# A change to a kernel

A Trainium2 kernel in raw Bass. Each change is traced through the code before it is run; then its result is given, and at the end why.

## The inputs

From the reference program:

~~~python
D_MODEL = 1024
BATCH = 1
SEQ = 2048
DEPTH = 2
DEC_BATCH = 8
DEC_SEQ = 1
PAST_LEN = 2048
PAGE_SIZE = 128
D_MIX = D_MODEL
A_HEADS = 8
A_KV_HEADS = 2
A_HEAD_DIM = 64
A_GROUP = A_HEADS // A_KV_HEADS
A_WIDTH = A_HEADS * A_HEAD_DIM
KV_WIDTH = A_KV_HEADS * A_HEAD_DIM
WINDOW = 128
BLOCK = 128
ROPE_THETA = 10000.0
B_WIDTH = D_MIX // 4
B_HEAD_DIM = 64
B_HEADS = B_WIDTH // B_HEAD_DIM
DECAY_LORA = 32
AAA_LORA = 32
B_SHIFT = 3 * B_WIDTH + DECAY_LORA + AAA_LORA
LNX_EPS = 1e-5 * 8 ** 2
C_WIDTH = D_MIX - A_WIDTH - B_WIDTH
C_BLOCKS = 4
C_BLOCK_DIM = C_WIDTH // C_BLOCKS
CONV_W = 4
LRU_C = 8.0
EPS = 1e-6
IN_SIZES = (A_WIDTH, KV_WIDTH, KV_WIDTH, A_WIDTH, B_SHIFT, B_WIDTH, C_WIDTH, C_WIDTH)
P_IN = sum(IN_SIZES)
IN_OFFSETS = tuple(int(o) for o in np.cumsum(IN_SIZES)[:-1])
B_OFFSETS = (B_WIDTH, 2 * B_WIDTH, 3 * B_WIDTH, 3 * B_WIDTH + DECAY_LORA)
kernel_name = "hymba_swa_rwkv7_rglru_step"
~~~

The reference program's inputs, by name, type and shape:

~~~text
x_prompt: float32 [1, 2048, 1024]
x_sample: float32 [8, 1, 1024]
c_prompt: float32 [1, 1024]
c_sample: float32 [8, 1024]
cache_swa_k: float32 [2, 8, 128, 2, 64]
cache_swa_v: float32 [2, 8, 128, 2, 64]
state_rwkv_shift: float32 [2, 8, 832]
state_rwkv_wkv: float32 [2, 8, 4, 64, 64]
state_lru_conv: float32 [2, 8, 3, 256]
state_lru_h: float32 [2, 8, 256]
norm_pre: float32 [2, 1024]
norm_post: float32 [2, 1024]
w_mod: float32 [2, 1024, 3072]
b_mod: float32 [2, 3072]
w_in: float32 [2, 1024, 2880]
w_out: float32 [2, 1024, 1024]
attn_sinks: float32 [2, 8]
rwkv_mu: float32 [2, 832]
rwkv_w0: float32 [2, 256]
rwkv_w_up: float32 [2, 32, 256]
rwkv_a0: float32 [2, 256]
rwkv_a_up: float32 [2, 32, 256]
rwkv_k_k: float32 [2, 256]
rwkv_k_a: float32 [2, 256]
rwkv_r_k: float32 [2, 4, 64]
rwkv_lnx_w: float32 [2, 256]
rwkv_lnx_b: float32 [2, 256]
lru_conv_w: float32 [2, 4, 256]
lru_conv_b: float32 [2, 256]
lru_gate_a_w: float32 [2, 4, 64, 64]
lru_gate_a_b: float32 [2, 256]
lru_gate_x_w: float32 [2, 4, 64, 64]
lru_gate_x_b: float32 [2, 256]
lru_lambda: float32 [2, 256]
~~~

## The kernel

This version passes the check below. Parts that the changes do not touch are left out, as marked.

~~~python
from contextlib import ExitStack
import numpy as np
import concourse.bass as bass
from concourse import mybir
ALU = mybir.AluOpType
ACT = mybir.ActivationFunctionType
F32 = mybir.dt.float32
BF16 = mybir.dt.bfloat16
AX_X = mybir.AxisListType.X
P = 128
D = 1024
KC = D // P
SEQ = 2048
NT = SEQ // P
DEPTH = 2
B = 8
HD = 64
HALF = HD // 2
HEADS = 8
KV = 2
CH = 64
NCH = P // CH
PAIRS = 2
U = PAIRS * NCH
LORA = 32
SHIFT = 832
PAST = 2048
SCALE = HD ** -0.5
EPS = 1e-6
# ... lines 30 to 34 left out
PIN = 2880
C_R, C_K, C_V, C_WA, C_KA, C_VA, C_XC, C_Q, C_GB, C_GC, C_GA = (
    0, 256, 512, 768, 832, 960, 1088, 1344, 1856, 2112, 2368)
COLUMNS_IN = {C_VA: 1728, C_XC: 1472, C_Q: 960}
PRM = {}
# ... lines 40 to 49 left out
DCST = {}
for _name, _n in (("perm", 128), ("stack", 64), ("rowb", 8), ("cos", 1), ("sin", 1)):
    DCST[_name] = (sum(n for _, n in DCST.values()), _n)
NDCST = sum(n for _, n in DCST.values())
def DONE(n):
    return n + 2
# ... lines 56 to 70 left out
def over(ap, axis, count):
    v = ap.unsqueeze(axis)
    shape = list(v.shape)
    shape[axis] = count
# ... lines 75 to 98 left out
def AT(step, l):
    steps = next(x for x in (PE_STEPS, ACT_STEPS, DVE_STEPS) if step in x)
    return l * len(steps) + steps.index(step) + 1
DCHUNKS = [(128 * j, 128) for j in range(6)] + [(C_WA, 64), (C_KA, 128)] + [(C_Q + 128 * j, 128) for j in range(4)] + \
    [(C_XC, 128), (C_XC + 128, 128), (C_VA, 128), (C_GB, 128), (C_GB + 128, 128), (C_GC, 128), (C_GC + 128, 128)] + \
    [(C_GA + 128 * j, 128) for j in range(4)]
DGROUPS = ((C_R, 512, (0, 1, 2, 3)), (C_V, 448, (4, 5, 6, 7)), (C_Q, 512, (8, 9, 10, 11)), (C_VA, 384, (14, 12, 13)),
           (C_GB, 512, (15, 16, 17, 18)), (C_GA, 512, (19, 20, 21, 22)))
MODG = 3 * D // 512
MROW, MFOLD = (1, 2, 4, 6, 8, 10), (3, 5, 7, 9, 11, 12)
CG = 32
# ... lines 110 to 112 left out
HEADG = 2 * D // 512
ROWS = HEADG + len(DGROUPS) + 2
# ... lines 115 to 118 left out
def program(nc, d):
    with ExitStack() as ctx:
        def sb(name, shape, dt=F32):
            return ctx.enter_context(nc.sbuf_tensor(name, shape, dt))
        def sem(name):
            return ctx.enter_context(nc.semaphore(name))
        Win = sb("w_in", [P, KC, PIN])
# ... lines 126 to 142 left out
        hT = sb("hT", [P, KC, 2, P])
        stA = sb("stA", [P, 512])
        stBC = sb("stBC", [P, 2, 4, P])
        qk = sb("qk", [P, 640])
        rope = sb("rope", [P, 64])
        pB = sb("pB", [P, 7, P + 1])
        xs = sb("xs", [P, 7, P])
# ... lines 150 to 156 stand in the diff
        W1 = sb("W1", [P, 4, 256])
        W2 = sb("W2", [P, 4, 256])
# ... lines 159 to 163 left out
        Q = sb("Q", [P, U, CH])
        RH = sb("RH", [P, PAIRS, HD])
        Ub = sb("Ub", [P, PAIRS, HD])
        S = sb("S", [P, 2, PAIRS, HD])
# ... lines 168 to 170 left out
        Sp = sb("sp", [P, 2, PAIRS, HD])
# ... lines 172 to 175 left out
        xsT = sb("xsT", [P, KC, B])
# ... lines 177 to 186 left out
        stB = stBC[:, 0].rearrange("p c t -> p (c t)")
        qT = stA[:, :].rearrange("p (c t) -> p c t", c=4)
# ... lines 189 to 198 stand in the diff
        smp = {k: sem("d_" + k) for k in SAMPLE_SEMS}
        L = {k: sem("l_" + k) for k in (
            "const", "prm", "win", "win_rk", "win_wka", "win_v", "win_gb", "wout", "wmod0", "wmod1", "wmod2", "wmod3", "wmod4", "wmod5", "mod_mm", "modT_mm", "row_mm", "row_out", "act_head", "mod_act", "x2_in", "mod_out", "gpc", "gp_mm", "g0_mm", "g0_out",
# ... lines 202 to 221 stand in the diff
        dq1, dq2, dkk, dyv, dbv = (view(2 * B) for _ in range(5))
        Vc = RB[:, :].rearrange("p (b c) -> p b c", b=B)
# ... lines 224 to 236 stand in the diff
        ysp = yT[:, 4:6, :].rearrange("p a t -> p (a t)").rearrange("p (k b) -> p k b", b=CG)
        ys = ysp[:, :, 0:B]
        PTd = yT[:, 1, 0:64]
        Pnd = yT[:, 2, 0:64]
        Vnd = yT[:, 3, :]
# ... lines 242 to 248 stand in the diff
        flat = lambda v: v.rearrange("p (k c) -> p k c", c=P)
        wnext = [flat(xa[:, :]), hT[:, :, 0, :], flat(RA[:, 0:1024]), flat(KB[:, :, :].rearrange("p a b -> p (a b)")),
                 hT[:, :, 1, :], flat(RB[:, :])]
        hrow = [qk[:, 0:512], stA[:, :]]
        wlate = wmod[0:3] + [hT[:, :, 1, :]] + wmod[4:6]
        junk2 = stBC[:, :, :, :].rearrange("p a c t -> p (a c) t")
        x2 = KB[:, :, :].rearrange("p a b -> p (a b)")
        wmod_in = [L["wmod%d" % b] for b in range(NWM)]
        def par(l, name, rows=P):
            o, n = PRM[name]
            return prm[0:rows, l, o:o + n]
        def con(name):
            o, n = CST[name]
            return cst[:, o:o + n]
# ... lines 263 to 275 stand in the diff
        def _(sp):
            sp.sem_inc(L["y_out"], 16)
            sp.sem_inc(L["state"], 16)
            sp.dma_start(cT[:, :, :], d["cT"]).then_inc(L["c_in"], 16)
            def load_w_mod(l, q):
                if q >= NWM:
                    sp.wait_ge(L["mod_mm"], l * 24 + (q - NWM + 1))
                sp.dma_start(wmod[q % NWM], d["w_mod"][l, q]).then_inc(wmod_in[q % NWM], 16)
            def load_late(first, end):
                for i in range(first, end):
                    b = LATE[i % 6]
                    sp.wait_ge(L["mod_mm"], 4 * HEADG + max(i - 5, 0))
                    if b == 3:
                        sp.wait_ge(L["modT_mm"], 1)
                    sp.dma_start(wlate[b], d["w_mod"][0, 4 * HEADG + i]).then_inc(wmod_in[b], 16)
            def load_w_in(l):
                for name, col, width in WIN_PIECES:
                    c = COLUMNS_IN[col] if col in COLUMNS_IN else col
                    sp.dma_start(Win[:, :, col:col + width], d["w_in"][l][:, :, c:c + width]).then_inc(L[name], 16)
# ... lines 295 to 301 left out
            sp.dma_start(qk[:, 0:384], d["masks"]).then_inc(L["const"], 16)
            for l in range(DEPTH):
                src = d["x_prompt"] if l == 0 else d["x_mid"]
                dst = d["y_prompt"] if l == DEPTH - 1 else d["x_mid"]
                def rows(x, i):
                    return x[bass.ds(i * P, P), :]
                def load_x(i):
                    sp.dma_start(xa[:, :], rows(src, i)).then_inc(L["x_in"], 16)
# ... lines 310 to 312 left out
                def residual_and_store(i, n):
                    sp.wait_ge(s["y_mm"], DONE(n))
                    sp.dma_start(xr, rows(src, i)).then_inc(L["xr_in"], 16)
                    sp.wait_ge(s["o_ready"], DONE(n))
                    sp.dma_start(rows(dst, i), ob).then_inc(L["y_out"], 16)
                def load_next(q):
                    if q >= NWM:
                        sp.wait_ge(L["mod_mm"], 24 + (q - NWM + 1))
# ... lines 321 to 326 stand in the diff
                    load_x(0)
                    load_rope(0, 0)
                    load_x2(rows(src, 1))
                    sp.dma_start(xsT[:, :, :], d["x_s"]).then_inc(smp["x_s"], 16)
# ... lines 331 to 343 left out
                if mixed:
# ... lines 345 to 351 left out
                    sp.wait_ge(s["y_mm"], DONE(m))
                    sp.dma_start(xr, rows(src, m)).then_inc(L["xr_in"], 16)
                    load_next(3)
                    sp.wait_ge(s["gbc_mm"], DONE(m))
# ... lines 356 to 380 stand in the diff
                sp.wait_ge(smp["dve"], AT("u", l))
                sp.wait_ge(smp["dve"], AT("qrows", l))
                sp.dma_start(d["ko_s"][l], drq[:, 0, :]).then_inc(smp["stored"], 16)
                sp.dma_start(d["vo_s"][l], pj[:, 14, :]).then_inc(smp["stored"], 16)
                sp.dma_start(d["shifto_s"][l], pj[:, 0:7, :]).then_inc(smp["stored"], 16)
                sp.dma_start(d["convo_s"][l], dcnew).then_inc(smp["stored"], 16)
                sp.wait_ge(smp["dve"], AT("s_new", l))
                sp.dma_start(d["wkvo_s"][l], dS).then_inc(smp["stored"], 16)
                sp.wait_ge(smp["dve"], AT("h_new", l))
                sp.dma_start(d["ho_s"][l], dh0).then_inc(smp["stored"], 16)
# ... lines 391 to 394 left out
            sp.dma_start(d["y_s"], xsT[:, :, :]).then_inc(smp["x_s"], 16)
# ... lines 396 to 398 left out
            sp.wait_ge(L["y_out"], DEPTH * NT * 16 + 16)
        @block.tensor
        def _(pe):
# ... lines 402 to 414 left out
            def column_groups(out, lhs, rhs):
                for k in range(KC):
                    c = CG * (k % 4)
                    last = mm(out[c:c + CG, :], lhs[:, k, :], rhs(k), start=k < 4, stop=k >= 4)
                return last
            for l in range(DEPTH):
                def to_channels(buf, row, out, rows, chunks):
                    pe.wait_ge(L["row_out"], row + 1)
                    for start, width, column in chunks:
                        last = mm(out[0:width, column:column + rows], buf[:, start:start + width],
                                  fold[:, 0:rows], start=True, stop=True)
                    return last
                def mod_channels(g):
                    return to_channels(rowbuf[g % 2], g, M0, 1 + B, [(P * j, P, 9 * (4 * g + j)) for j in range(4)])
                def mod_chunks(*qs):
                    for q in qs:
                        g, j = q // 4, q % 4
                        pe.wait_ge(wmod_in[q % NWM], 64 + (q // NWM + 1) * 16)
                        column_groups(MB[g][:, P * j:P * j + P], cnext, lambda k: wnext[q % NWM][:, k, :])\
                            .then_inc(L["mod_mm"], 1)
# ... lines 435 to 440 left out
                mixed = l < DEPTH - 1
                if l == 0:
                    pe.wait_ge(L["padded"], 1)
                    pe.wait_ge(L["layer_end"], 1)
                    for q in range(4 * HEADG):
                        pe.wait_ge(wmod_in[q % NWM], (q // NWM + 1) * 16)
                        g, j = q // 4, q % 4
                        column_groups((G0, G1)[g % 2][:, P * j:P * j + P], cpad, lambda k: wmod[q % NWM][:, k, :])\
                            .then_inc(L["mod_mm"], 1)
                        if j == 3 and g > 0:
                            mod_channels(g - 1)
                    mod_channels(HEADG - 1).then_inc(L["modT_mm"], 1)
                    pe.wait_ge(L["const"], 32)
                def late_chunks(g):
                    for j in range(4):
# ... lines 456 to 458 left out
                        column_groups((M5, M4)[g][:, P * j:P * j + P], cpad, lambda k: wlate[b][:, k, :])\
                            .then_inc(L["mod_mm"], 1)
                def late_folds():
                    for g in range(2):
                        pe.wait_ge(L["mod_act"], 2)
                        for j in range(4):
# ... lines 465 to 470 stand in the diff
                        last = mm(GP[l][k // 4][:, P * (k % 4):P * (k % 4) + P],
                                  gpc[:, k, 0:1].to_broadcast([P, P]), ident, start=True, stop=True)
# ... lines 473 to 484 left out
                def fill_rk(m, H):
                    pe.wait_ge(s["hT_hi"], DONE(m))
                    pe.wait_ge(s["gbc_out"], BEFORE(m))
# ... lines 488 to 516 left out
                def tile(n, b, ahead, next2):
                    H, Hn = hT[:, :, b, :], hT[:, :, 1 - b, :]
                    def filler(i):
                        j, c = i // 2, 256 * (i // 2 % 2)
                        col = (C_GB if b else C_GA) + P * j
# ... lines 522 to 592 left out
                    for u in range(U):
                        last = T(M3[:, P * u:P * u + P], BK[:, u, :, :])
                    last.then_inc(s["btT_mm"], 1)
                    pe.wait_ge(s["gates_ready"], DONE(n))
                    pe.wait_ge(s["q_init"], DONE(n))
# ... lines 598 to 608 stand in the diff
                    last.then_inc(s["qT_mm"], 1)
                    multiply(3)
# ... lines 611 to 621 left out
                    scores(0, M3, M4).then_inc(s["s0_mm"], 1)
# ... lines 623 to 691 left out
                    probs(0, M3, M4).then_inc(s["pT0_mm"], 1)
                    solve(1)
                    pe.wait_ge(s["pn1"], DONE(n))
                    probs(1, M0, M1).then_inc(s["pT1_mm"], 1)
                    next_state(1)
                    outputs(1).then_inc(s["y_mm"], 1)
# ... lines 698 to 704 left out
                    values(1).then_inc(s["pv_mm"], 1)
                    if ahead:
                        fill_rk(n + 1, Hn)
# ... lines 708 to 714 stand in the diff
                        last = T(M3[:, P * p:P * p + P], ytm[:, NCH * p:NCH * p + NCH, :])
                    last.then_inc(s["ynT_mm"], 1)
                    if ahead:
# ... lines 718 to 725 stand in the diff
                    pe.wait_ge(s["yB_ready"], DONE(n))
                    def project(h, o):
                        for k in range(KC):
# ... lines 729 to 731 left out
                    pe.wait_ge(L["wout"], (l + 1) * 16)
                    project(0, M5).then_inc(s["o0_mm"], 1)
# ... lines 734 to 757 stand in the diff
                if l == 0:
# ... lines 759 to 788 left out
                tile(l * NT + NT - 2, 0, True, False)
# ... lines 790 to 807 stand in the diff
                for k in range(2):
                    for r, o in zip((slice(0, LORA), slice(LORA, 2 * LORA)), (M0, M1)):
# ... lines 810 to 812 left out
                mm(M2[:, 0:16], ones, dq1[:, :], start=True, stop=True).then_inc(smp["pe"], 1)
                pe.wait_ge(smp["dve"], AT("u", l))
                for c in range(2):
                    for r, o in zip(half, (M3, G1)):
# ... lines 817 to 823 stand in the diff
                              dx[half[r], 4 + u // 8, u % 8:u % 8 + 1].to_broadcast([HD, HD]), dcon("stack")[half[r], :],
# ... lines 825 to 827 left out
                mm(M5[:, 64:80], ones, dq2[:, :], start=True, stop=True).then_inc(smp["pe"], 1)
# ... lines 829 to 831 left out
                pe.wait_ge(smp["kv_in"], (l + 1) * 96)
# ... lines 833 to 849 left out
                mm(M0[:, 0:16], ones, dyv[:, :], start=True, stop=True).then_inc(smp["pe"], 1)
                pe.wait_ge(smp["dve"], AT("ysq", l))
                mm(M0[:, 16:32], ones, dq1[:, :], start=True, stop=True).then_inc(smp["pe"], 1)
# ... lines 853 to 855 left out
                T(M5[:, 0:64], Pd[0:64, 0:P], 64).then_inc(smp["pe"], 1)
# ... lines 857 to 863 left out
                for h in range(2):
# ... lines 865 to 871 stand in the diff
                pe.wait_ge(smp["dve"], AT("osq", l))
                for k in range(KC):
                    last = mm(M4[:, 0:B], one, dsq[:, k, :], start=k == 0, stop=k == KC - 1)
# ... lines 875 to 878 left out
        def _(act):
# ... lines 880 to 883 left out
            def load_small(l):
                for i in range(2):
                    act.dma_start(lora[LORA * i:LORA * i + LORA, :], d["lora"][l, LORA * i:LORA * i + LORA,
                                                                              2 * P * i:2 * P * i + 2 * P]).then_inc(L["prm"], 16)
                o, width = PRM["gxb"]
                for i, r in enumerate(half):
                    for w in range(2):
                        c = CH * (w if i == 0 else 1 - w)
                        act.dma_start(gatew[r, :, c:c + CH], d["gatew"][l, r, 2 * w:2 * w + 2, r]).then_inc(L["prm"], 16)
                    act.dma_start(gxs[half[1 - i], :], d["prm"][l, r, o:o + width]).then_inc(L["prm"], 16)
# ... lines 894 to 907 left out
            for l in range(DEPTH):
                def x_square(m, junk, i):
                    if i == 1:
                        act.wait_ge(L["x2_in"], (l + 1) * 16)
                    else:
                        act.wait_ge(L["x_in"], (m + 1 - l if i == 0 else m - l) * 16)
                    A(junk, (x2 if i == 1 else xa[:, :]).rearrange("p (k t) -> p k t", k=KC), ACT.Square, accum_out=small[:, 0:1])\
                        .then_inc(s["x_squared"], 1)
# ... lines 916 to 968 left out
                mixed = l < DEPTH - 1
# ... lines 970 to 976 left out
                def tile(n, b, ahead, next2):
# ... lines 978 to 1016 left out
                    act.wait_ge(L["y_out"], n * 16 + 16)
# ... lines 1018 to 1023 left out
                    A(la2, laa, ACT.Square).then_inc(s["lru_exps"], 1)
                    power(3)
                    act.wait_ge(s["qT_mm"], DONE(n))
                    A(kT[:, P:2 * P], M3[:, 0:P], ACT.Copy)
# ... lines 1028 to 1033 stand in the diff
                    if b == 0:
                        last = A(stBC[:, :, 0:2, :], first, ACT.Copy)
# ... lines 1036 to 1042 left out
                    def exps(j, neg, done):
                        act.wait_ge(neg, DONE(n))
                        A(small[:, 40 + 4 * j:44 + 4 * j], small[:, 32 + 4 * j:36 + 4 * j], ACT.Exp)
                        for k in range(4):
                            last = A(Pm[:, j, k, :], Pm[:, j, k, :], ACT.Exp,
                                     bias=small[:, 16 + 4 * j + k:17 + 4 * j + k], scale=SCALE,
                                     accum_out=small[:, 24 + 4 * j + k:25 + 4 * j + k])
# ... lines 1050 to 1074 left out
                    if b == 0:
                        A(stBC[:, 0, 2:4, :], second[:, 0], ACT.Silu).then_inc(s["ga_out"], 1)
# ... lines 1077 to 1081 left out
                    last.then_inc(s["gbc_out"], 1)
                    if next2:
                        act.wait_ge(s["pv_mm"], DONE(n))
# ... lines 1085 to 1091 left out
                    fused = mixed and not ahead
                    if fused:
                        mod_row(0)
# ... lines 1095 to 1111 stand in the diff
                        mod_row(4)
# ... lines 1113 to 1116 left out
                if l == 0:
# ... lines 1118 to 1122 left out
                    for k in range(DEPTH):
                        act.wait_ge(L["sp1"], k + 1)
                        A(spc[:, k, 1, :], spc[:, k, 0, :], ACT.Exp, scale=-1.0).then_inc(L["sp2"], 1)
                        act.wait_ge(L["sp1"], k + 1)
                        act.wait_ge(L["sp3"], 2 * k + 1)
                        A(spc[:, k, 5, :], spc[:, k, 2, :], ACT.Ln).then_inc(L["sp2"], 1)
                copy_rk(l * NT)
                x_square(l * NT + 1, junk2, 1)
                copy_wka(l * NT)
                copy_v(l * NT)
                def late_row(g):
                    act.wait_ge(L["mod_mm"], 20 + 4 * g)
                    A(hrow[g], (M5, M4)[g][:, :], ACT.Copy).then_inc(L["mod_act"], 1)
# ... lines 1136 to 1146 left out
                act.wait_ge(s["o_ready"], DONE(l * NT + NT - 1))
# ... lines 1148 to 1150 left out
                act.wait_ge(smp["dve"], AT("proj", l))
                A(dsg[:, :, :], pj[:, 15:23, :], ACT.Silu).then_inc(smp["act"], 1)
                act.wait_ge(smp["dve"], AT("xs", l))
# ... lines 1154 to 1180 left out
                A(Pd[0:64, :], M1[0:64, 0:P + 1], ACT.Exp, bias=dm[0:64, 2:3], scale=SCALE,
                  accum_out=dm[0:64, 4:5]).then_inc(smp["act"], 1)
# ... lines 1183 to 1197 left out
        def _(pool):
            for name in POOL_SEMS:
                pool.sem_inc(s[name], TILE_STEPS.get(name, 1))
            tt, ts = nc.gpsimd.tensor_tensor, nc.gpsimd.tensor_scalar
# ... lines 1202 to 1254 left out
        def _(dve):
            for name in DVE_SEMS:
                dve.sem_inc(s[name], TILE_STEPS.get(name, 1))
            tt, stt, ts = nc.vector.tensor_tensor, nc.vector.scalar_tensor_tensor, nc.vector.tensor_scalar
            cp, red, rcp, ms = nc.vector.tensor_copy, nc.vector.tensor_reduce, nc.vector.reciprocal, nc.vector.memset
# ... lines 1260 to 1300 left out
            for l in range(DEPTH):
# ... lines 1302 to 1312 left out
                if l == 0:
                    for k in range(DEPTH):
# ... lines 1315 to 1332 left out
                        ts(spc[:, k, 9, :], spc[:, k, 8, :], -LRU_C, None, ALU.mult).then_inc(L["sp3"], 1)
# ... lines 1334 to 1341 left out
                mixed = l < DEPTH - 1
                dl.start(l)
# ... lines 1344 to 1359 stand in the diff
                v3 = lambda t: t.rearrange("p (c t) -> p c t", c=2)
                v4 = lambda t: t.rearrange("p (u c) -> p u c", c=CH)
                def token_shift(m):
# ... lines 1363 to 1369 left out
                    tt(xs[0:64, 6, :], xs[0:64, 6, :], pB[0:64, 6, 1:P + 1], ALU.add).then_inc(s["xs_ready"], 1)
                    dve.wait_ge(s["xs_ready"], DONE(m))
                    cp(pB[:, :, 0:1], pB[:, :, P:P + 1]).then_inc(s["carried"], 1)
                    dve.wait_ge(s["y_mm"], BEFORE(m))
# ... lines 1374 to 1377 left out
                    front(nc.vector.tensor_tensor_scan(cum, con("reset"), sgw, 0.0, ALU.mult, ALU.add))
# ... lines 1379 to 1395 left out
                def tile(n, b, ahead, next2):
# ... lines 1397 to 1413 left out
                        link(last)
# ... lines 1415 to 1420 stand in the diff
                    gram = [m[:, :].rearrange("p (u w c) -> p u w c", w=2, c=CH) for m in (M3, M4)]
                    for r, m in zip(half, gram):
                        stt(NW[r, 0], m[lower, :, 0, :], -1.0, over(con("mst")[lower, :], 1, U), ALU.mult, ALU.mult)
# ... lines 1424 to 1429 left out
                    tt(Q[:, :, :], NW[:, 0], over(eye[:, :], 1, U), ALU.add).then_inc(s["q_init"], 1)
# ... lines 1431 to 1461 left out
                    link(tt(qk[:, :].rearrange("p (h f) -> p h f", f=HALF),
# ... lines 1463 to 1468 stand in the diff
                    stt(lth, la2, 1.0, lth, ALU.add, ALU.mult).then_inc(s["lru_t"], 1)
# ... lines 1470 to 1516 left out
                    for c in range(2):
                        last = nc.vector.tensor_tensor_scan(lh[:, c, :], laa[:, c, :], la2[:, c, :], hcar[:, c:c + 1],
# ... lines 1519 to 1524 stand in the diff
                    maxima(1, 0, M0, M1)
                    link(maxima(1, 1, M0, M1))
# ... lines 1527 to 1532 left out
                    cp(PT[:, 1, :, :], M4[:, :].rearrange("p (k q) -> p k q", k=4)).then_inc(s["pT0_dve"], 1)
                    dve.wait_ge(s["pT1_mm"], DONE(n))
                    dve.wait_ge(s["pv0_mm"], DONE(n))
                    cp(PT[:, 1, :, :], M1[:, :].rearrange("p (k q) -> p k q", k=4)).then_inc(s["pT1_dve"], 1)
# ... lines 1537 to 1558 left out
                    cp(mk[:, 0:P], mkprev[:, 1, :]).then_inc(s["window_moved"], 1)
                    dve.wait_ge(s["gbc_out"], DONE(n))
                    tt(yT[:, 6:8, :], yT[:, 6:8, :], lh[:, :, :], ALU.mult).then_inc(s["yC_ready"], 1)
# ... lines 1562 to 1575 left out
                    tt(yT[:, 4:6, :], yT[:, 4:6, :], yb[:, :].rearrange("p (c t) -> p c t", c=2), ALU.mult)\
                        .then_inc(s["yB_ready"], 1)
                    if ahead:
# ... lines 1579 to 1585 stand in the diff
                    dve.wait_ge(L["xr_in"], (n + 1) * 16)
                    tt(ob, ob, xr, ALU.add).then_inc(s["o_ready"], 1)
# ... lines 1588 to 1594 left out
                cp(stBC[:, 0], M4[:, :].rearrange("p (c t) -> p c t", c=4)).then_inc(L["g0_out"], 1)
# ... lines 1596 to 1599 left out
                    tile(l * NT + 2 * i + 1, 1, True, True)
                tile(l * NT + NT - 2, 0, True, False)
# ... lines 1602 to 1616 stand in the diff
                cw, cb = par(l, "cw"), par(l, "cb")
                dl(tt(du[:, :, :], pj[:, 12:14, :], over(cw[:, 6:8], 2, B), ALU.mult))
# ... lines 1619 to 1702 left out
                if mixed:
                    dve.wait_ge(L["mod_act"], 3 + MFOLD[5])
                    modulation(l + 1)
                    cleared(l + 1)
                dve.wait_ge(smp["pe"], AT("pv_mm", l))
# ... lines 1708 to 1711 left out
                signal(last, "ys")
                if mixed:
# ... lines 1714 to 1720 stand in the diff
                dve.wait_ge(smp["pe"], AT("ossq_mm", l))
                signal(ts(dr1[:, :], M4[:, 0:B], 1.0 / D, EPS, ALU.mult, ALU.add), "oms")
# ... lines 1723 to 1728 left out
                tt(xsT[:, :, :], xsT[:, :, :], dh[:, :, :], ALU.add).then_inc(L["layer_end"], 1)
                dve.wait_ge(L["layer_end"], l + 2)
def _lay_out(inp):
# ... lines 1732 to 1783 left out
    reset = np.tile((np.arange(256) % CH != 0).astype(f), (P, 1))
# ... lines 1785 to 1798 left out
    a["dcst"] = np.concatenate([perm, np.tile(np.eye(HD, dtype=f), (2, 1)), rowb, cos[PAST, i % HALF][:, None],
# ... lines 1800 to 1806 left out
def kernel(**inputs):
# ... lines 1808 to 1813 left out
    d["x_mid"] = nc.dram_tensor("x_mid", (SEQ, D), F32, kind="Internal").ap()
# ... lines 1815 to 1834 left out
~~~

## The check

Each version is built for the chip and then run in the instruction-level simulator with its race detector on. The run must end, and the outputs must be finite and agree with the reference within bounds. A version can fail by a data race, a semaphore race, a deadlock, NaN or inf, wrong values, a read of memory that it has not written, or a refusal by the build. The simulator fills memory that was never written with NaN and refuses most reads of bytes that still belong to an earlier tile.

## Change 1, to the kernel above

~~~diff
--- before.py
+++ after.py
@@ -150,7 +150,7 @@
         yT = sb("yT", [P, KC, P])
         kT = sb("kT", [P, 2 * P])
         Vt = sb("Vt", [P, 2, P])
-        RA = sb("RA", [P, 2048])
+        RA = sb("RA", [P, 2056])
         RB = sb("RB", [P, 1024])
         small = sb("small", [P, 64])
         tw = sb("tw", [2 * LORA, P])
@@ -189,10 +189,10 @@
         G24 = G[:, 0, :].rearrange("p (u w c) -> p u w c", u=U, w=2)
         G3T = G[:, 1, 0:256].rearrange("p (u c) -> p u c", c=CH)
         xr = G[:, 0:2, :].rearrange("p a b -> p (a b)")
-        ob = RA[:, 1024:2048]
+        ob = RA[:, 1032:2056]
         lu, lgr, lgi, lth, laa, la2 = (RA[:, 256 * k:256 * k + 256].rearrange("p (c t) -> p c t", c=2)
                                            for k in range(6))
-        Pm = RA[:, :].rearrange("p (j s k) -> p j s k", j=2, k=256)
+        Pm = RA[:, 0:2048].rearrange("p (j s k) -> p j s k", j=2, k=256)
         PT = RB[:, :].rearrange("p (f s q) -> p f s q", f=2, q=P)
         rot = RB[:, 0:640]
         s = {k: sem("s_" + k) for k in TILE_SEMS + list(TILE_STEPS)}
@@ -202,20 +202,16 @@
             "gp_out", "sp1", "sp2", "sp3", "settled", "padded", "state", "x_in", "rope_in", "xr_in", "y_out",
             "dve_t", "c_in", "dve_x", "pool_t", "pool_x", "pool_w", "act_t", "dve_l", "zeros", "layer_end", "dve_d")}
         at = [0]
+        work = stBC[:, 1].rearrange("p c t -> p (c t)")
         def view(n, *shape):
-            v = RA[:, at[0]:at[0] + n]
+            v = work[:, at[0]:at[0] + n]
             at[0] += n
-            if len(shape) == 2:
-                v = v.rearrange("p (a b) -> p a b", b=shape[1])
-            elif len(shape) == 3:
-                v = v.rearrange("p (a b c) -> p a b c", b=shape[1], c=shape[2])
-            return v
-        KTs = view(B * (P + 1), B, P + 1)
-        dcst = view(NDCST)
-        dshift = view(7 * B, 7, B)
-        dconv = view(6 * B, 2, 3, B)
-        dcnew = view(6 * B, 2, 3, B)
-        dh0 = view(2 * B, 2, B)
+            return v.rearrange("p (a b) -> p a b", b=shape[1]) if shape else v
+        KTs = RA[:, 0:B * (P + 1)].rearrange("p (a b) -> p a b", b=P + 1)
+        dcst = [pB[:, 0, 1:P + 1], pB[:, 1, 1:NDCST - P + 1]]
+        dshift = pB[:, 2, 1:7 * B + 1].rearrange("p (a b) -> p a b", b=B)
+        dconv, dcnew = (pB[:, k, 1:6 * B + 1].rearrange("p (a b c) -> p a b c", b=3, c=B) for k in (3, 4))
+        dh0 = pB[:, 5, 1:2 * B + 1].rearrange("p (a b) -> p a b", b=B)
         pj = view(23 * B, 23, B)
         dx = view(7 * B, 7, B)
         du, dv1, dkr, dkm, da, dw, dgr, dgi, dth, daa = (view(2 * B, 2, B) for _ in range(10))
@@ -224,13 +220,13 @@
         dS = W1[:, :, :].rearrange("p a b -> p (a b)")
         dT1 = W2[:, :, :].rearrange("p a b -> p (a b)")
         dSw = hT[:, 0:4, :, :].rearrange("p k w t -> p (k w t)")
-        dsq = stA[:, 0:64].rearrange("p (c b) -> p c b", b=B)
-        dhp = Q[:, :, :].rearrange("p u c -> p (u c)").rearrange("p (k b) -> p k b", b=CG)
+        dsq = stBC[:, 0, 0, 0:64].rearrange("p (c b) -> p c b", b=B)
+        dhp = stBC[:, 0, 2:4, :].rearrange("p a t -> p (a t)").rearrange("p (k b) -> p k b", b=CG)
         dh = dhp[:, :, 0:B]
         dsg = stA[:, 128:192].rearrange("p (c b) -> p c b", b=B)
         drq = stA[:, 192:232].rearrange("p (c b) -> p c b", b=B)
         dtw = stA[:, 232:240]
-        dr1, dr2, dm = stA[:, 240:248], stA[:, 248:256], stA[:, 256:264]
+        dr1, dr2, dm = stBC[:, 0, 0, 64:72], stBC[:, 0, 0, 72:80], stA[:, 256:264]
         Pd = stA[:, 264:393]
         dg64 = stA[:, 393:457]
         cpad, cnext = (v.rearrange("p a t -> p (a t)").rearrange("p (k b) -> p k b", b=CG) for v in (yT[:, 6:8, :], xs[:, 4:6, :]))
@@ -242,7 +238,7 @@
         kkr = bonv[:, :]
         def dcon(name):
             o, n = DCST[name]
-            return dcst[:, o:o + n]
+            return dcst[0][:, o:o + n] if o < P else dcst[1][:, o - P:o - P + n]
         wmod = [v.rearrange("p (k c) -> p k c", c=P) for v in (
             RA[:, 0:1024], RA[:, 1024:2048], W1[:, :, :].rearrange("p a b -> p (a b)"),
             W2[:, :, :].rearrange("p a b -> p (a b)"), xr, RB[:, :])]
@@ -263,13 +259,14 @@
         ident = con("ident")
         ones = con("ones")
         rowbuf = [hT[:, 2 * b:2 * b + 2, :, :].rearrange("p k w t -> p (k w t)") for b in range(2)]
-        srow = [xs[:, 0:4, :].rearrange("p k t -> p (k t)"), qk[:, 0:512]]
+        srow = [xs[:, 0:4, :].rearrange("p k t -> p (k t)"), stA[:, :]]
+        orow = [srow[0], qk[:, 0:512]]
         mrow = [W1[:, 2 * h:2 * h + 2, :].rearrange("p a b -> p (a b)") for h in range(2)]
         PS = {k: ctx.enter_context(nc.psum_tensor(k, [P, 512], F32))
               for k in ("G0", "G1", "M0", "M1", "M2", "M3", "M4", "M5")}
         G0, G1, M0, M1, M2, M3, M4, M5 = PS["G0"], PS["G1"], PS["M0"], PS["M1"], PS["M2"], PS["M3"], PS["M4"], PS["M5"]
         HB = (M5, M2)
-        MB = (M0, M1, G0, M2, M0, M1)
+        MB = (M4, M2, G1, M3, M2, G1)
         GP = ((M5, M0), (M1, M2))
         block = ctx.enter_context(nc.Block())
         @block.sync
@@ -321,6 +318,14 @@
                     sp.dma_start(wnext[q % NWM], d["w_mod"][1, q]).then_inc(wmod_in[q % NWM], 16)
                 def load_x2(x):
                     sp.dma_start(x2, x).then_inc(L["x2_in"], 16)
+                def load_small(m):
+                    sp.wait_ge(s["carried"], DONE(m))
+                    for buf, x in ((dcst[0], d["dcst"][:, 0:P]), (dcst[1], d["dcst"][:, P:NDCST]), (dshift, d["shift_s"][l]),
+                                   (dconv, d["conv_s"][l]), (dh0, d["h_s"][l])):
+                        sp.dma_start(buf, x).then_inc(smp["in_small"], 16)
+                def load_keys():
+                    for k in range(4):
+                        sp.dma_start(KTs[:, 2 * k:2 * k + 2, 0:P], d["kc"][l][:, 2 * k:2 * k + 2, :]).then_inc(smp["kv_in"], 16)
                 mixed = l < DEPTH - 1
                 if l == 0:
                     sp.wait_ge(L["layer_end"], 1)
@@ -356,25 +361,33 @@
                     load_next(4)
                     sp.wait_ge(s["pv_mm"], DONE(m))
                     load_next(5)
+                    load_small(m)
                     for q in range(NWM, 24):
                         load_next(q)
+                    sp.wait_ge(L["mod_mm"], 48 - 3)
+                    load_keys()
                     sp.wait_ge(s["o_ready"], DONE(m))
                     sp.dma_start(rows(dst, m), ob).then_inc(L["y_out"], 16)
                     sp.wait_ge(L["mod_mm"], 48)
                 else:
-                    residual_and_store(NT - 1, l * NT + NT - 1)
-                sp.wait_ge(L["y_out"], (l + 1) * NT * 16 + 16)
-                for buf, x in ((dcst, d["dcst"]), (dshift, d["shift_s"][l]), (dconv, d["conv_s"][l]), (dh0, d["h_s"][l])):
-                    sp.dma_start(buf, x).then_inc(smp["in_small"], 16)
-                for k in range(4):
-                    sp.dma_start(KTs[:, 2 * k:2 * k + 2, 0:P], d["kc"][l][:, 2 * k:2 * k + 2, :]).then_inc(smp["kv_in"], 16)
-                sp.dma_start(Vc, d["vc"][l]).then_inc(smp["kv_in"], 16)
+                    m = l * NT + NT - 1
+                    load_small(m)
+                    sp.wait_ge(s["y_mm"], DONE(m))
+                    sp.dma_start(xr, rows(src, NT - 1)).then_inc(L["xr_in"], 16)
+                    load_keys()
+                    sp.dma_start(dS, d["wkv_s"][l]).then_inc(smp["kv_in"], 16)
+                    sp.wait_ge(s["pv_mm"], DONE(m))
+                    sp.dma_start(Vc, d["vc"][l]).then_inc(smp["kv_in"], 16)
+                    sp.wait_ge(s["o_ready"], DONE(m))
+                    sp.dma_start(rows(dst, NT - 1), ob).then_inc(L["y_out"], 16)
                 if mixed:
+                    sp.dma_start(Vc, d["vc"][l]).then_inc(smp["kv_in"], 16)
+                    sp.wait_ge(L["modT_mm"], 3 + MODG)
+                    sp.dma_start(dS, d["wkv_s"][l]).then_inc(smp["kv_in"], 16)
+                    sp.wait_ge(L["y_out"], (l + 1) * NT * 16 + 16)
                     load_x2(d["x_mid"][P:2 * P, :])
                     sp.dma_start(xa[:, :], d["x_mid"][0:P, :]).then_inc(L["x_in"], 16)
                     load_rope(0, (l + 1) * NT)
-                    sp.wait_ge(L["modT_mm"], 3 + MODG)
-                sp.dma_start(dS, d["wkv_s"][l]).then_inc(smp["kv_in"], 16)
                 if l < DEPTH - 1:
                     sp.wait_ge(smp["pe"], AT("proj_mm", l))
                     load_w_in(l + 1)
@@ -465,6 +478,13 @@
                             last = mm(M5[:, 36 * g + 9 * j:36 * g + 9 * j + 9], hrow[g][:, P * j:P * j + P], fold[:, 0:1 + B],
                                       start=True, stop=True)
                         last.then_inc(L["modT_mm"], 1)
+                def sample_rows(g):
+                    col, width, _ = DGROUPS[g]
+                    column_groups((M0, M1)[g % 2][:, 0:width], dhp, lambda k: Win[:, k, col:col + width]).then_inc(L["row_mm"], 1)
+                def sample_channels(g):
+                    first, _, chunks = DGROUPS[g]
+                    return to_channels(srow[g % 2], HEADG + l * (ROWS - HEADG) + g, G0, B,
+                                       [(DCHUNKS[j][0] - first, DCHUNKS[j][1], B * j) for j in chunks])
                 def post_gain():
                     pe.wait_ge(L["gpc"], l + 2)
                     for k in range(KC):
@@ -598,11 +618,19 @@
                     multiply(1)
                     squares(2)
                     filler(1)
+                    if not ahead:
+                        pe.wait_ge(smp["dve"], AT("sq", l))
+                        for k in range(KC):
+                            last = mm(M4[:, 0:B], con("reset")[:, 1:2].to_broadcast([P, P]), dsq[:, k, :], start=k == 0,
+                                      stop=k == KC - 1)
+                        last.then_inc(smp["pe"], 1)
                     multiply(2)
                     squares(3)
                     filler(2)
                     pe.wait_ge(s["rope_ready"], DONE(n))
                     pe.wait_ge(s["bt_out"], DONE(n))
+                    if not ahead:
+                        pe.wait_ge(smp["dve"], AT("ms", l))
                     T(M3[:, 0:P], qk[:, 512:640])
                     for k in range(4):
                         last = T(M4[:, P * k:P * k + P], qk[:, P * k:P * k + P])
@@ -708,7 +736,11 @@
                     fused = mixed and not ahead
                     if fused:
                         pe.wait_ge(L["padded"], 2)
-                        mod_chunks(0, 1, 2, 3, 4, 5)
+                        mod_chunks(0, 1, 2, 3)
+                    if not ahead:
+                        pe.wait_ge(smp["dve"], AT("h", l))
+                        sample_rows(0)
+                        sample_rows(1)
                     pe.wait_ge(s["yn_ready"], DONE(n))
                     pe.sem_inc(L["settled"], 1)
                     for p in range(PAIRS):
@@ -718,8 +750,8 @@
                         fill_wka(n + 1, Hn)
                         fill_v(n + 1, Hn)
                     if fused:
-                        mod_chunks(6, 7)
                         mod_fold(0)
+                        mod_chunks(4, 5, 6, 7)
                     pe.wait_ge(s["yC_ready"], DONE(n))
                     pe.wait_ge(s["s_ready"], STEP(n, 2, 2))
                     pe.wait_ge(s["yA_ready"], DONE(n))
@@ -734,24 +766,32 @@
                     if ahead:
                         front(n + 1)
                     else:
-                        pe.wait_ge(smp["dve"], AT("sq", l))
-                        for k in range(KC):
-                            last = mm(M3[:, 0:B], con("reset")[:, 1:2].to_broadcast([P, P]), dsq[:, k, :], start=k == 0,
-                                      stop=k == KC - 1)
-                        last.then_inc(smp["pe"], 1)
+                        pe.wait_ge(s["gbc_out"], DONE(n))
+                        sample_channels(0)
+                        sample_rows(2)
+                        sample_channels(1)
+                        sample_rows(3)
                     if fused:
-                        pe.wait_ge(s["gbc_out"], DONE(n))
                         mod_chunks(8, 9, 10, 11)
                         mod_fold(1)
-                        mod_chunks(12, 13)
+                        pe.wait_ge(L["mod_act"], MFOLD[0])
                     project(1, M4).then_inc(s["o1_mm"], 1)
+                    if not ahead:
+                        sample_channels(2)
+                        sample_rows(4)
+                        sample_channels(3)
+                        sample_rows(5)
                     if fused:
-                        mod_chunks(14, 15)
+                        mod_chunks(12, 13, 14, 15)
                         mod_fold(2)
-                        pe.wait_ge(L["mod_act"], 3 + MFOLD[0])
+                    if not ahead:
+                        sample_channels(4)
+                        sample_channels(5).then_inc(smp["pe"], 1)
+                    if fused:
+                        pe.wait_ge(L["mod_act"], MFOLD[1])
                         mod_chunks(16, 17, 18, 19)
                         mod_fold(3)
-                        pe.wait_ge(L["mod_act"], 3 + MFOLD[1])
+                        pe.wait_ge(L["mod_act"], MFOLD[2])
                         mod_chunks(20, 21, 22, 23)
                         mod_fold(4)
                         mod_fold(5)
@@ -790,18 +830,6 @@
                 tile(l * NT + NT - 1, 1, False, False)
                 one = con("reset")[:, 1:2].to_broadcast([P, P])
                 pe.wait_ge(s["o1_mm"], BEFORE((l + 1) * NT))
-                pe.wait_ge(smp["dve"], AT("h", l))
-                def proj_channels(g):
-                    first, _, chunks = DGROUPS[g]
-                    return to_channels(srow[g % 2], HEADG + l * (ROWS - HEADG) + g, M1, B, [(DCHUNKS[j][0] - first, DCHUNKS[j][1], B * j) for j in chunks])
-                for g, (col, width, _) in enumerate(DGROUPS):
-                    if mixed and g == 1:
-                        pe.wait_ge(L["mod_act"], 3 + MFOLD[5])
-                    column_groups((G1, G0)[g % 2][:, 0:width], dhp, lambda k: Win[:, k, col:col + width])\
-                        .then_inc(L["row_mm"], 1)
-                    if g > 0:
-                        proj_channels(g - 1)
-                proj_channels(len(DGROUPS) - 1).then_inc(smp["pe"], 1)
                 pe.wait_ge(smp["dve"], AT("proj", l))
                 mm(M5[:, 0:5 * B], dcon("perm"), pj[:, 7:12, :], start=True, stop=True).then_inc(smp["pe"], 1)
                 pe.wait_ge(smp["act"], AT("tw", l))
@@ -817,7 +845,7 @@
                         last = mm(o[:, B * c:B * c + B], gatew[r, c, :], du[r, c, :], start=True, stop=True)
                 last.then_inc(smp["pe"], 1)
                 units = [(u + 8 * (r ^ w), r) for w in range(2) for u in range(8) for r in range(2)]
-                pe.wait_ge(smp["in_small"], (l + 1) * 64)
+                pe.wait_ge(smp["in_small"], (l + 1) * 80)
                 pe.wait_ge(smp["dve"], AT("xs", l))
                 for u, r in units:
                     last = mm((M4, G0)[u // 8][half[r], HD * (u % 8):HD * (u % 8) + HD],
@@ -865,7 +893,7 @@
                     column_groups((G0, G1)[h], ysp, lambda k: Wout[:, k, 512 * h:512 * h + 512])\
                         .then_inc(L["row_mm"], 1)
                 for h in range(2):
-                    last = to_channels(srow[h], HEADG + l * (ROWS - HEADG) + len(DGROUPS) + h, M3, B, [(P * j, P, B * (4 * h + j)) for j in range(4)])
+                    last = to_channels(orow[h], HEADG + l * (ROWS - HEADG) + len(DGROUPS) + h, M3, B, [(P * j, P, B * (4 * h + j)) for j in range(4)])
                 last.then_inc(smp["pe"], 1)
                 if mixed:
                     x_lo((l + 1) * NT)
@@ -1028,6 +1056,9 @@
                     A(qT[:, :, :], M4[:, :].rearrange("p (c t) -> p c t", c=4), ACT.Copy).then_inc(s["qT_ready"], 1)
                     act.wait_ge(s["lru_t"], DONE(n))
                     A(lth, lth, ACT.Sqrt).then_inc(s["lru_root"], 1)
+                    if not ahead:
+                        act.wait_ge(smp["dve"], AT("ms", l))
+                        A(dr2[:, :], dr1[:, :], ACT.Sqrt).then_inc(smp["act"], 1)
                     power(4)
                     act.wait_ge(s["ga_mm"], DONE(n))
                     first, second = (o[:, :].rearrange("p (j w t) -> p w j t", j=2, w=2) for o in (G1, G0))
@@ -1095,17 +1126,14 @@
                         mod_row(1)
                         mod_copy(0)
                     act.wait_ge(s["o0_mm"], DONE(n))
-                    A(RB[:, 0:512] if ahead else stB, M5[:, :], ACT.Square, accum_out=small[:, 3:4])
+                    A(RB[:, 0:512] if ahead else qk[:, 0:512], M5[:, :], ACT.Square, accum_out=small[:, 3:4])
                     if ahead:
                         decays(n + 1)
-                    else:
-                        act.wait_ge(smp["dve"], AT("ms", l))
-                        A(dr2[:, :], dr1[:, :], ACT.Sqrt).then_inc(smp["act"], 1)
                     if fused:
                         mod_row(2)
                         mod_copy(1)
                     act.wait_ge(s["o1_mm"], DONE(n))
-                    A(RB[:, 512:1024] if ahead else qk[:, 0:512], M4[:, :], ACT.Square, accum_out=small[:, 4:5]).then_inc(s["o_squared"], 1)
+                    A(RB[:, 512:1024] if ahead else yT[:, 0:4, :].rearrange("p k t -> p (k t)"), M4[:, :], ACT.Square, accum_out=small[:, 4:5]).then_inc(s["o_squared"], 1)
                     if fused:
                         mod_row(3)
                         mod_copy(2)
@@ -1344,16 +1372,16 @@
                 def signal(ins, step):
                     ins.then_inc(smp["dve"], 1)
                     dve.wait_ge(smp["dve"], AT(step, l))
-                def sample_input():
-                    dl(ms(dhp, 0.0))
-                    signal(tt(dsq[:, :, :], xsT[:, :, :], xsT[:, :, :], ALU.mult), "sq")
-                    dve.wait_ge(smp["pe"], AT("ssq_mm", l))
-                    signal(ts(dr1[:, :], M3[:, 0:B], 1.0 / D, EPS, ALU.mult, ALU.add), "ms")
+                def sample_scaled():
                     dve.wait_ge(smp["act"], AT("root", l))
                     dl(rcp(dr2[:, :], dr2[:, :]))
                     dl(tt(dh[:, :, :], xsT[:, :, :], over(dr2[:, :], 1, KC), ALU.mult))
                     dl(tt(dh[:, :, :], dh[:, :, :], gs[:, :, 1:1 + B], ALU.mult))
                     signal(tt(dh[:, :, :], dh[:, :, :], mod[:, 0:8, 1:1 + B], ALU.add), "h")
+                def copy_rows():
+                    for g, (_, width, _) in enumerate(DGROUPS):
+                        dve.wait_ge(L["row_mm"], l * (ROWS - HEADG) + (g + 1))
+                        cp(srow[g % 2][:, 0:width], (M0, M1)[g % 2][:, 0:width]).then_inc(L["row_out"], 1)
                 xsk = xs[:, 2:4, :].rearrange("p c t -> p (c t)")
                 xsr = xs[:, 0:2, :].rearrange("p c t -> p (c t)")
                 xsv = xs[:, 4:6, :].rearrange("p c t -> p (c t)")
@@ -1415,6 +1443,9 @@
                     cp(xcb[:, :, 0:3], xcb[:, :, P:P + 3]).then_inc(s["conv_ready"], 1)
                     dve.wait_ge(s["bonus_mm"], DONE(n))
                     tt(bonv[:, :], G1[:, 0:256], xsv, ALU.mult).then_inc(s["bonus_out"], 1)
+                    if not ahead:
+                        dl(ms(dhp, 0.0))
+                        signal(tt(dsq[:, :, :], xsT[:, :, :], xsT[:, :, :], ALU.mult), "sq")
                     dve.wait_ge(s["o_ready"], BEFORE(n))
                     dve.wait_ge(s["gB_mm"], DONE(n))
                     lower, upper = half
@@ -1463,6 +1494,9 @@
                             qk[:, :].rearrange("p (h f) -> p h f", f=HALF), over(rope[:, 0:32], 1, 20), ALU.mult))
                     tt(q4[:, :, 0, :], q4[:, :, 0, :], r4[:, :, 0, :], ALU.subtract)
                     tt(q4[:, :, 1, :], q4[:, :, 1, :], r4[:, :, 1, :], ALU.add).then_inc(s["rope_ready"], 1)
+                    if not ahead:
+                        dve.wait_ge(smp["pe"], AT("ssq_mm", l))
+                        signal(ts(dr1[:, :], M4[:, 0:B], 1.0 / D, EPS, ALU.mult, ALU.add), "ms")
                     product(2)
                     power_T(3)
                     dve.wait_ge(s["lru_exps"], DONE(n))
@@ -1519,6 +1553,8 @@
                                                             ALU.mult, ALU.add)
                     link(last)
                     cp(hcar[:, :].unsqueeze(2), lh[:, :, P - 1:P])
+                    if not ahead:
+                        sample_scaled()
                     if mixed and not ahead:
                         pad(cnext)
                     dve.wait_ge(s["s1_mm"], DONE(n))
@@ -1579,7 +1615,7 @@
                         token_shift(n + 1)
                         operands(n + 1)
                     else:
-                        sample_input()
+                        copy_rows()
                     dve.wait_ge(s["o_root"], DONE(n))
                     stt(ob[:, 0:512], M5[:, :], small[:, 60:61], gp[:, 0:512], ALU.mult, ALU.mult)
                     link(stt(ob[:, 512:1024], M4[:, :], small[:, 60:61], gp[:, 512:1024], ALU.mult, ALU.mult))
@@ -1602,15 +1638,12 @@
                 tile(l * NT + NT - 1, 1, False, False)
                 dve.wait_ge(s["o_ready"], BEFORE((l + 1) * NT))
                 dl(ms(ysp, 0.0))
-                for g, (_, width, _) in enumerate(DGROUPS):
-                    dve.wait_ge(L["row_mm"], l * (ROWS - HEADG) + (g + 1))
-                    cp(srow[g % 2][:, 0:width], (G1, G0)[g % 2][:, 0:width]).then_inc(L["row_out"], 1)
-                dve.wait_ge(smp["in_small"], (l + 1) * 64)
+                dve.wait_ge(smp["in_small"], (l + 1) * 80)
                 dve.wait_ge(smp["pe"], AT("proj_mm", l))
                 dl(ms(pj[:, 6, :], 0.0))
-                cp(pj[0:64, 6, :], M1[0:64, 6 * B:7 * B])
-                cp(pj[:, 0:6, :], M1[:, 0:6 * B].rearrange("p (c b) -> p c b", b=B))
-                signal(cp(pj[:, 7:23, :], M1[:, 7 * B:23 * B].rearrange("p (c b) -> p c b", b=B)), "proj")
+                cp(pj[0:64, 6, :], G0[0:64, 6 * B:7 * B])
+                cp(pj[:, 0:6, :], G0[:, 0:6 * B].rearrange("p (c b) -> p c b", b=B))
+                signal(cp(pj[:, 7:23, :], G0[:, 7 * B:23 * B].rearrange("p (c b) -> p c b", b=B)), "proj")
                 dl(tt(dx[:, :, :], dshift[:, :, :], pj[:, 0:7, :], ALU.subtract))
                 dl(tt(dx[:, :, :], dx[:, :, :], over(par(l, "mu"), 2, B), ALU.mult))
                 signal(tt(dx[:, :, :], dx[:, :, :], pj[:, 0:7, :], ALU.add), "xs")
@@ -1714,7 +1747,7 @@
                     x_mean((l + 1) * NT)
                 for h in range(2):
                     dve.wait_ge(L["row_mm"], l * (ROWS - HEADG) + (len(DGROUPS) + h + 1))
-                    cp(srow[h], (G0, G1)[h][:, :]).then_inc(L["row_out"], 1)
+                    cp(orow[h], (G0, G1)[h][:, :]).then_inc(L["row_out"], 1)
                 dve.wait_ge(smp["pe"], AT("o_mm", l))
                 dl(cp(dh[:, :, :], M3[:, 0:64].rearrange("p (c b) -> p c b", b=B)))
                 signal(tt(dsq[:, :, :], dh[:, :, :], dh[:, :, :], ALU.mult), "osq")
~~~

### Trace

1. The hunks, in order.
- `RA` grows to 2056 columns; `ob` moves to `RA[:, 1032:2056]`; `KTs` is `RA[:, 0:1032]`.
- `view` cuts from `work = stBC[:, 1]`; `dcst`, `dshift`, `dconv`, `dcnew`, `dh0` move into `pB[:, 0..5, 1:]`.
- `dsq`, `dr1`, `dr2` go to `stBC[:, 0, 0, 0:80]`, `dhp` to `stBC[:, 0, 2:4]`; `dcon` is split.
- `srow[1]` becomes `stA`; `orow` keeps the old pair; `MB = (M4, M2, G1, M3, M2, G1)`.
- SP: `load_small` (5 DMAs, `in_small` 80), `load_keys`, `Vc`, `dS` move ahead of the `y_out` wait.
- PE: `sample_rows` (M0/M1) and `sample_channels` (G0) enter the last tile; the sum of squares goes to M4; `mod_chunks` is regrouped; `mod_act` waits change from `3 + MFOLD[0]`, `3 + MFOLD[1]` to `MFOLD[0..2]`.
- ACT: the sample Sqrt moves earlier; Square junk goes to `qk[:, 0:512]` and `yT[:, 0:4]`.
- - DVE: "sq", "ms" and `sample_scaled` move earlier in the last tile, and `copy_rows` enters it.

2. Sizes. `work` holds 512 columns: `pj` 184, `dx` 56, ten of 16, five of 16, total 480. `NDCST` = 128+64+8+1+1 = 202, so `dcst[1]` is `pB[:, 1, 1:75]`, 74 wide, matching `d["dcst"][:, P:NDCST]`. `KTs` is 8·129 = 1032 and ends where `ob` starts. `RA` grows by 32 bytes a partition; the SBUF total cannot be formed. Five DMAs give 80 a layer, and both printed `in_small` waits read 80.

3. M4 for the sum of squares. It is written after the waits on `g_ready`, `gates_ready` and `q_init`; the DVE reads the gram in M4 before it increments `g_ready`. The later transposes into M4 wait on `AT("ms", l)`, which follows the DVE read of `M4[:, 0:B]`. Both sides are ordered.

4. `dhp` and `dsq` in `stBC[:, 0]`. ACT writes `stBC[:, :, 0:2]` and `stBC[:, 0, 2:4]` only under `if b == 0`; the last tile has b = 1. Who reads those gates in tile NT−1, and when, is left out.

5. Who counts `mod_act`? `late_row(g)` increments it for g = 0, 1, and `late_folds` waits for 2. The unchanged DVE line `dve.wait_ge(L["mod_act"], 3 + MFOLD[5])` and the removed PE lines all add 3, so three increments precede the fused phase, and `MROW`, `MFOLD` count inside it. The printed ACT order fits `MROW = (1, 2, 4, 6, 8, 10)`, `MFOLD = (3, 5, 7, 9, 11, 12)`: `mod_row(0)` gives 4, `mod_row(1)` 5, `mod_copy(0)` 6, `mod_row(2)` 7, `mod_copy(1)` 8, `mod_row(3)` 9, `mod_copy(2)` 10, `mod_row(4)` 11. The new waits drop the 3: `MFOLD[0]` = 3, `MFOLD[1]` = 5, `MFOLD[2]` = 7.

6. Is the dropped offset a fault? The wait for 3 is already met before tile NT−1 starts, for 5 at `mod_row(1)`, for 7 at `mod_row(2)`. The banks to guard:
- `project(1, M4)` overwrites `MB[0]` = M4. `mod_row(0)` reads M4, and if `mod_fold(0)` waits on `3 + MROW[0]`, that read is ordered. In the old code chunks 16–19 wrote `MB[4]` = M0 = `MB[0]` after `3 + MFOLD[0]`, which is `mod_copy(0)`. That wait points to `mod_fold(g)` writing its folded result into `MB[g]` and `mod_copy(g)` reading it there; the bodies are left out.
- By the same pairing the new code needs M4 free of `mod_copy(0)` (6) before `project(1, M4)`, M2 free of `mod_copy(1)` (8) before chunks 16–19, and G1 free of `mod_copy(2)` (10) before chunks 20–23. The indices 0, 1, 2 match these exactly and the values are each 3 short.

7. Does another wait cover the gap? If `mod_fold(g)` waits for `mod_row(g)`, ACT order covers the gap only where that `mod_row(g)` comes after the `mod_copy` in question in the order of step 5. `mod_fold(1)` needs 5, which precedes `mod_copy(0)` at 6, so M4 is not covered. This order disagrees with the new PE code on one point, which bears on what `MROW` counts: the diff does not touch ACT's order, and ACT issues `mod_row(0)`, `mod_row(1)`, `mod_copy(0)`, then waits on `o0_mm`. The PE issues chunks 4–7 before `project(0)`, so `mod_row(1)` can run and no cycle forms. The count of step 5 stands.

8. Other orderings between `mod_copy(0)` and `project(1, M4)`. The PE waits on `gbc_out` (ACT increments it before `mod_row(0)`), on `yC_ready`, `yA_ready`, `yB_ready`, and on `row_out` from DVE `copy_rows`, which waits only on `row_mm`. None of the printed waits follows ACT's `mod_copy(0)`. The Trainium skill page PSUM — Partial Sum Buffer states that two engines on one bank and quadrant at once collide, so an unordered ACT read of M4 against the PE write is a conflict. For chunks 16–19, `mod_fold(2)` needing 7 precedes `mod_copy(1)` at 8, and for 20–23 `mod_fold(3)` needing 9 precedes 10; the same gap repeats.

9. ACT junk write `qk[:, 0:512]`. It follows `o0_mm`. `srow[1]` has left `qk`, and the transposes of `qk` precede `project(0)` on the PE. `orow[1]` is written by DVE after `o_root`, which follows the squares. Ordered. The junk `yT[:, 0:4]` is written after `o1_mm`, the last reader of `yT`.

10. `sample_rows` and the row handshake. Rows 0 and 1 write M0 and M1 after `values(1)`; DVE's copy of M1 into `PT[:, 1]` feeds `values(1)`, whose waits are left out. Row g+2 follows `sample_channels(g)`, which waits for `row_out` of copy g, so the bank is free. Copy g+2 into `srow[g % 2]` waits on `row_mm` of row g+2, issued after `sample_channels(g)`; matmuls complete in program order by the Trainium skill page TensorE: Matmul & The Clock Gate. `copy_rows` needs row 5, which follows `project(1)`, and DVE waits on `o_root` only afterwards: no cycle in printed lines. `srow[1]` = `stA` holds `qT`, read by the scores before `row_mm`.

11. SP moves. In layer 0 `load_keys` waits for `mod_mm` 45, chunk 20 (24 + 21), past the last use of `wnext[2]` = `RA[:, 0:1024]` at q = 20. Columns 1024–1031 belonged to `Pm` and `la` views, finished earlier in the tile. In layer 1 `load_keys` follows `y_mm`, incremented after `probs(1)`, the PE reader of `Pm`. `dS` overwrites `W1` after `y_mm`; the readers of `W1` are left out. `Vc` overwrites `RB` after `pv_mm`. `load_small` follows `carried`, the last printed read of `pB`; column 0 is untouched. `kv_in` still totals 6·16 = 96.

12. Weighing. Shapes, counts and the row handshake close. The three `mod_act` waits lack the offset that the unchanged DVE wait and the removed lines carry, so the first is met before the fused phase and orders nothing. The first consequence is `project(1, M4)` in the last tile of layer 0 writing the bank with no printed wait behind `mod_copy(0)`. The body of `mod_fold` is unprinted, which leaves some room for a pass, but the printed counts point to an unordered PSUM access; the forecast is a data race.

Verdict before the run: it fails with a data race (chance of passing: 17 in 100).

### Result

The version failed with a data race.

~~~text
PsumBankConflict: PSUM bank conflict (core 0): PE WRITE(M4) and the earlier Activation READ(M4) both use PSUM bank 6, partitions 0-31, and nothing orders them: the earlier instruction is Activation instruction #1239 and engine PE is only synchronized with Activation instructions through #1238.
Prior Instruction I-6065 : ACT Activation wait:S[l_modT_mm]>=4 out=[dt.float32@modr_set:[[216, 128], [1, 36]]] in=[dt.float32@M4_set:[[512, 128], [1, 36]], 0, 1, 0] func=ActivationFunctionType.Copy  update:S[l_mod_act]++1
Current Instruction I-2787 :  PE Matmult wait:S[l_mod_act]>=3 out=[dt.float32@M4_set:[[512, 128], [1, 512]]] in=[dt.float32@w_out_set+512:[[8192, 128], [1, 512]], dt.float32@yT_set:[[1024, 128], [1, 128]]] start_tensor_calc=True stop_tensor_calc=False tile_size=(128, 128) tile_position=(0, 0) 
~~~

## Trying a fix

Steps 6 and 7 found it. PE's write of M4 under `l_mod_act>=3` is `project(1, M4)`; ACT instruction #1239, waiting for `l_modT_mm>=4` and adding to `l_mod_act`, is the likely `mod_copy(0)`. Restoring the offset gives 6; the same slip at `MFOLD[1]` and `MFOLD[2]` is mended to 8 and 10.

~~~diff
--- before.py
+++ after.py
@@ -775,5 +775,5 @@
                         mod_chunks(8, 9, 10, 11)
                         mod_fold(1)
-                        pe.wait_ge(L["mod_act"], MFOLD[0])
+                        pe.wait_ge(L["mod_act"], 3 + MFOLD[0])
                     project(1, M4).then_inc(s["o1_mm"], 1)
                     if not ahead:
@@ -789,8 +789,8 @@
                         sample_channels(5).then_inc(smp["pe"], 1)
                     if fused:
-                        pe.wait_ge(L["mod_act"], MFOLD[1])
+                        pe.wait_ge(L["mod_act"], 3 + MFOLD[1])
                         mod_chunks(16, 17, 18, 19)
                         mod_fold(3)
-                        pe.wait_ge(L["mod_act"], MFOLD[2])
+                        pe.wait_ge(L["mod_act"], 3 + MFOLD[2])
                         mod_chunks(20, 21, 22, 23)
                         mod_fold(4)
~~~

The waits become 6, 8 and 10, so M4, M2 and G1 are written only after their folded results are copied out. No cycle shows: `mod_copy(0)` precedes ACT's wait on `o0_mm`, `mod_copy(1)` needs `project(0, M5)`, chunks and a fold, all issued before `project(1, M4)`, and `mod_copy(2)` needs `o1_mm` and `mod_fold(2)`, both ahead of the last wait. The remaining risk is a second fault in the moved loads or in left-out readers of `W1`, `pB` and `stBC`; a pass is more likely. Chance of passing: 77 in 100.

The patched version failed with a data race.

~~~text
RaceCondition: Single-core race (core 0)
WRITE(stBC) without proper synchronization with prior op READ(stBC) which is DVE instruction #2376, but this WRITE is only synchronized with DVE instructions through #2374.
Prior Instruction I-8448 : DVE TensorTensor wait:S[l_dve_d]>=46 out=[dt.float32@stBC_set+256:[[1024, 128], [32, 8], [1, 8]]] in=[dt.float32@stBC_set+256:[[1024, 128], [32, 8], [1, 8]], dt.float32@stBC_set+72:[[1024, 128], [0, 8], [1, 8]]] op=AluOpType.mult  update:S[l_dve_d]++1
Current Instruction I-6159 : ACT Activation wait:S[l_x2_in]>=32 out=[dt.float32@stBC_set:[[1024, 128], [1, 1024]], dt.float32@small_set:[[64, 128], [1, 1]]] in=[dt.float32@kb_set:[[1024, 128], [1, 1024]], 0, 1, 0] func=ActivationFunctionType.Square  update:S[s_x_squared]++1
~~~

### A second try, on top of the first

The run shows the first fault gone and another one that it hid. Change 1 put `dhp` at `stBC[:, 0, 2:4]` and `dr2` at offset 72. DVE #2376, I-8448, multiplies `dh` by `dr2` at the end of layer 0. ACT's I-6159, waiting for `l_x2_in>=32`, is layer 1's `x_square(l * NT + 1, junk2, 1)`: its junk covers all 1024 columns of `stBC`, and ACT is ordered only behind DVE #2374, likely the "oms" step. A repair can put ACT behind the last use of `dh`, which `layer_end` marks: 1 before the layers, 2 after layer 0. `pj` has the same slip: ACT's junk overwrites the source of two of the six printed stores, 6·16 = 96 in `stored`. Waiting in ACT covers both, with no space to find.

~~~diff
--- before.py
+++ after.py
@@ -1156,4 +1156,7 @@
                         A(spc[:, k, 5, :], spc[:, k, 2, :], ACT.Ln).then_inc(L["sp2"], 1)
                 copy_rk(l * NT)
+                if l > 0:
+                    act.wait_ge(L["layer_end"], l + 1)
+                    act.wait_ge(smp["stored"], l * 96)
                 x_square(l * NT + 1, junk2, 1)
                 copy_wka(l * NT)
~~~

`layer_end` reaches 2 only after the DVE's last read of `dh`, and `stored` reaches 96 only when the six stores have read their sources, so the junk write follows both. The DVE's end of layer 0 needs ACT's earlier root, not this square, so no cycle shows. The risks are left-out stores that also count in `stored`, a left-out dependence on this square, and further races at the seam of the layers. A pass is somewhat more likely than not. Chance of passing: 62 in 100.

The patched version passed the check.

The run confirms that the three offsets and the two ACT waits together remove both reported conflicts; the version was not run on a chip. The waits on `layer_end` and `stored` were not run apart. That `pj` lacked order is a guess at left-out lines, as is 96 being the full count. Only two of the six printed stores read `pj`; those of `convo_s` and `ho_s` read `dcnew` and `dh0` in `pB`, which `junk2` does not cover. The stores of `ko_s` and `wkvo_s` read `drq` in `stA` and `dS` in `W1`, which `junk2` does not cover either. The patch cures the faults. In return, the square into `junk2` and all ACT work issued after it in layer 1 no longer overlap the end of layer 0's sample work.

## Why change 1 failed

The deciding rule stands in the message and in the Trainium skill page PSUM — Partial Sum Buffer: two engines must be ordered on one bank and quadrant. In the earlier kernel `MB[0]` was M0, which `project(1, M4)` never wrote, and its reuse waited on `3 + MFOLD[0]`.

The second fault falls under another rule: a scratch output is a write to every byte it names, so it must follow the last read of whatever was moved there. Before the change `dh` lay in `Q` and `dr2` in `stA`, outside `junk2`, so the early square of layer 1 could run beside the end of layer 0's sample work.

A chip would be harmed by the first fault when the matmul writes M4 before ACT's read of it has finished: a matmul that comes first overwrites the 36 columns before they are copied, and for accesses that overlap in time that page states that a collision raises an error and corrupts reads.

The trace in hindsight. The forecast was right. Steps 5 to 8 decided it: the waits 3, 5, 7 against the needed 6, 8, 10, and the pair `mod_copy(0)` and `project(1, M4)`. Step 4 is false as worded: ACT writes those parts of `stBC` outside `if b == 0` too, since `x_square(l * NT + 1, junk2, 1)` writes all of `stBC` at the start of each layer. The trace missed this write over the moved sample buffers, and the second run reported it once the first fault was gone.

Steps 6 and 7 rested on left-out bodies. The first message settles that an ACT Copy reads M4 after `modT_mm>=4` and increments `mod_act`, and that the PE's order with ACT ends one instruction short, as step 7 worked out. The further gaps on M2 and G1 from step 8 are absent from the patched version, which waits for 8 and 10; they were not run alone. Steps 4, 10 and 11 left readers and waits unprinted. The pass of the patched version shows no fault there, but proves none of those readings line by line.

To carry over. When semaphore waits are moved or PSUM banks are reassigned, recount the semaphore's absolute value at the last reader of each reused bank, including increments from earlier phases. Compare each new wait with the unchanged waits that use the same table, since a dropped offset leaves a wait that is already met. When buffers move, list every writer of their new home, scratch outputs of the next layer included.
